# A change to a kernel

A Trainium2 kernel in Tile. Each change is traced through the code before it is run; then its result is given, and at the end why.

## The inputs

From the reference program:

~~~python
D_MODEL = 1024
BATCH = 1
SEQ = 1024
DEPTH = 2
DEC_BATCH = 8
DEC_SEQ = 4
PAST_LEN = 4096
PAGE_SIZE = 128
ATT_HEADS = 8
ATT_KV_HEADS = 2
HEAD_DIM = 64
GROUP = ATT_HEADS // ATT_KV_HEADS
ATT_WIDTH = ATT_HEADS * HEAD_DIM
KV_WIDTH = ATT_KV_HEADS * HEAD_DIM
WINDOW = 128
Q_BLOCK = 128
ROT_DIM = HEAD_DIM // 4
ROPE_THETA = 500000.0
HG_HEADS = 4
HG_DK = 128
HG_DV = 128
HG_KEY_WIDTH = HG_HEADS * HG_DK
HG_VAL_WIDTH = HG_HEADS * HG_DV
HG_CHUNK = 32
MIX_WIDTH = ATT_WIDTH + HG_VAL_WIDTH
IN_WIDTH = ATT_WIDTH + 2 * KV_WIDTH + 2 * HG_KEY_WIDTH + 2 * HG_VAL_WIDTH
D_FF = 4 * D_MODEL
EPS = 1e-6
kernel_name = 'hymba_swa_sink_hgrn2_decoder_step'
_drawn_inputs = setup_inputs
def setup_inputs(seed: int = 0) -> dict:
    key = jax.random.key(seed)
    ks = jax.random.split(key, 16)
    f32 = jnp.float32
    nrm = lambda k, shape: jax.random.normal(k, shape, dtype=f32)
    return {
        'x_prompt': nrm(ks[0], (BATCH, SEQ, D_MODEL)),
        'x_sample': nrm(ks[1], (DEC_BATCH, DEC_SEQ, D_MODEL)),
        'cache_k': nrm(ks[2], (DEPTH, DEC_BATCH, WINDOW, ATT_KV_HEADS, HEAD_DIM)),
        'cache_v': nrm(ks[3], (DEPTH, DEC_BATCH, WINDOW, ATT_KV_HEADS, HEAD_DIM)),
        'state_hgrn': 0.3 * nrm(ks[4], (DEPTH, DEC_BATCH, HG_HEADS, HG_DK, HG_DV)),
        'attn_norm': 1.0 + 0.02 * nrm(ks[5], (DEPTH, D_MODEL)),
        'w_in': nrm(ks[6], (DEPTH, D_MODEL, IN_WIDTH)) * D_MODEL ** -0.5,
        'att_sinks': 0.5 * nrm(ks[7], (DEPTH, ATT_HEADS)),
        'hgrn_lower_bounds': 0.1 * nrm(ks[8], (DEPTH, HG_KEY_WIDTH)),
        'hgrn_out_norm': 1.0 + 0.02 * nrm(ks[9], (DEPTH, HG_DV)),
        'w_o': nrm(ks[10], (DEPTH, MIX_WIDTH, D_MODEL)) * MIX_WIDTH ** -0.5,
        'mlp_norm': 1.0 + 0.02 * nrm(ks[11], (DEPTH, D_MODEL)),
        'w_up': nrm(ks[12], (DEPTH, D_MODEL, D_FF)) * D_MODEL ** -0.5,
        'w_down': nrm(ks[13], (DEPTH, D_FF, D_MODEL)) * D_FF ** -0.5,
        'final_norm': 1.0 + 0.02 * nrm(ks[14], (D_MODEL,)),
    }
def setup_inputs(seed=0):
    import zlib
    import numpy as np
    out = dict(_drawn_inputs(seed))
    spreads = {}
    factors = {'att_sinks': 148.734, 'hgrn_out_norm': 5.361, 'final_norm': 23.164, 'mlp_norm': 4.012}
    for name, (base, spread) in spreads.items():
        noise = np.random.default_rng([zlib.crc32(name.encode()), seed]).standard_normal(out[name].shape)
        drawn = base * np.exp(spread * noise) if base else spread * noise
        out[name] = __import__('jax').numpy.asarray(drawn.astype(out[name].dtype))
    for name, factor in factors.items():
        out[name] = (out[name] * factor).astype(out[name].dtype)
    return out
~~~

## The kernel

This version passes the check below. Parts that the changes do not touch are left out, as marked.

~~~python
import itertools
from contextlib import ExitStack
import concourse.bass as bass
import concourse.tile as tile
from concourse import mybir
from concourse._compat import with_exitstack
F32 = mybir.dt.float32
F32R = mybir.dt.float32r
U8 = mybir.dt.uint8
AF = mybir.ActivationFunctionType
ALU = mybir.AluOpType
AX = mybir.AxisListType
PSUM = bass.MemoryType.PSUM
P = 128
D = 1024
KD = D // P
NP = 1024
NS = 32
T = NP + NS
DEPTH = 2
NB = 8
DFF = 4096
IN_W = 2816
EPS = 1e-6
NEG = -1e30
HALF = [(0, 512), (512, 544)]
CHUNK = [[(0, 512)], [(0, 272), (272, 272)]]
LATENCY = 0.0
STEP = 0.1
SLACK = 6.0
TSW = 1.5
URGENT = 6.0
LP = 2
# ... lines 34 to 37 left out
LO = 0
PER = 1
KEY_E = 'V'
PRD_E = 'G'
QRY_E = 'V'
RAW = 3
E = mybir.EngineType
ENGINES = {E.PE, E.Activation, E.DVE, E.Pool, E.SP}
NPRE = 4
RP = 4
TAIL = [(0, (0, 512)), (1, (0, 352)), (1, (352, 192))]
# ... lines 49 to 54 stand in the diff
@with_exitstack
def tile_hybrid_step(
    ctx: ExitStack, tc: tile.TileContext,
    xt, ck, ckt, cv, st, an, mn, fn, win, wo, wu, wd, sinkb, srow, lbr, onr,
    ident_d, amask_d, smask_d, lmask_d, slmask_d, bmask_d, sel_d, cos_d, sin_d,
    yt, nkp, nvp, nsp, nks, nvs, nss,
):
    nc = tc.nc
    TE = nc.tensor
    clock, slack, port = [0.0], [0.0], [0.0]
# ... lines 65 to 73 stand in the diff
        return lo, lo + 1 + sum((c - 1) * d for d, c in rest), p, p + n
    def conflicts(x, write):
        a = state[key(x)] = [e for e in state.get(key(x), []) if e[1].end is None or e[1].end > clock[0]]
        lo, hi, p, q = extent(x)
        return [op for (l, h, r, t), op, w in a if (write or w) and l < hi and lo < h and r < q and p < t]
    def access(x, write, op):
        state.setdefault(key(x), []).append((extent(x), op, write))
    def ended(ops):
        return all(op.end is not None and op.end <= clock[0] for op in ops)
    def fresh(t, ring, bufs):
        r = rings.setdefault(ring, [])
        r.append(key(t[:, 0:1]))
        if len(r) > bufs:
            state[r[-1]] = [((0, 1 << 30, 0, P), op, False) for _, op, _ in state.get(r.pop(0), [])]
        return t
    def slot(ring, bufs, n=1):
        r = rings.get(ring, [])
        return all(ended(e[1] for e in state.get(k, [])) for k in r[:max(n - bufs + len(r), 0)])
    def there(x):
        return ended(op for _, op, w in state.get(key(x), []) if w)
    class Op:
        def __init__(self, eng, ins, outs, emit, cost, after=(), port=False):
            self.eng, self.emit, self.cost, self.end, self.port = eng, emit, cost, None, port
            self.prio, self.est, self.left, self.wake = clock[0] + slack[0], clock[0], 0, []
            self.seq = next(count)
            for op in {op for x in ins for op in conflicts(x, False)} | {
                    op for x in list(outs) + list(after) for op in conflicts(x, True)}:
                if op.end is None:
                    op.wake.append(self)
# ... lines 103 to 124 left out
    def advance(t):
        while True:
            first, eng = min(((max(e.at, min(op.est for op in e.ready)), i) for i, e in enumerate(engines) if e.ready),
# ... lines 128 to 130 left out
            eng = engines[eng]
            min((op for op in eng.ready if op.est <= first), key=lambda op: (op.prio + eng.extra(op), op.seq)).start(first)
    def drain(keys=None):
        while any(e.ready for e in engines) and (keys is None or any(
                op.end is None for k in keys for _, op, _ in state.get(k, []))):
            advance(advance(clock[0]))
    class Pool:
        def __init__(self, name, side="left"):
            self.guard = tc.tile_pool(name=name, bufs=1, reuse_waits="tile", side=side)
            self.pool, self.keys, self.used = self.guard.__enter__(), [], False
        def tile(self, *args, **kw):
            t = self.pool.tile(*args, **kw)
            self.keys.append(key(t[:, 0:1]))
            return t
# ... lines 145 to 189 left out
    V = Engine(nc.vector, lambda op, out, kw: 0.06 + cols(out if op != "tensor_reduce" else kw["in_"]) * (
        6.3e-3 if op == "reciprocal" else 0.7e-3 if op in ("tensor_scalar", "tensor_copy") else 1.05e-3), 0.13)
    S = Scalar(nc.scalar, act_cost, 0.14)
# ... lines 193 to 197 left out
    def dma(out, in_, after=()):
        own = lambda x: [x] if not x.tensor.name.startswith("o_") else []
        Op(DQ, own(in_), own(out), lambda: nc.sync.dma_start(out=out, in_=in_),
           lambda: 0.05 + cols(out) * out.shape[0] * 4 / 3.6e5, after).func = None
    const = ctx.enter_context(tc.tile_pool(name="const", bufs=1))
    wpool = ctx.enter_context(tc.tile_pool(name="wpool", bufs=2))
    act = ctx.enter_context(tc.tile_pool(name="act", bufs=16))
    psA = ctx.enter_context(tc.tile_pool(name="psA", bufs=2, space=PSUM))
    psM = ctx.enter_context(tc.tile_pool(name="psM", bufs=4, space=PSUM))
    dram = ctx.enter_context(tc.tile_pool(name="dram", bufs=1, space=bass.MemoryType.DRAM))
    ctx.enter_context(tc.manual_schedule(engines=ENGINES))
    def mx(name, own=False):
        tag, bufs = (name, 1) if own else ("mx", 4)
        return fresh(psM.tile([P, 512], F32, tag=tag, name=name, bufs=bufs), tag, bufs)
    def load_const(src, shape, name, dt=F32):
        t = const.tile(list(shape), dt, name=name)
        dma(out=t, in_=src)
        return t
    eps_t = const.tile([P, 1], F32, name="eps_t")
    V.memset(eps_t, EPS)
    qbd = const.tile([P, 2, 4, 2, 4, 4], F32, name="qbd")
    G.memset(qbd, 0.0)
    carry = const.tile([P, 4, P], F32, name="carry")
    ones_r = const.tile([P, P], F32R, name="ones_r")
    V.memset(carry[:, 0], 1.0)
    V.tensor_copy(out=ones_r, in_=carry[:, 0])
    ones = ones_r.bitcast(F32)
    rstd = [const.tile([P, n], F32, name=f"rstd{h}") for h, (_, n) in enumerate(HALF)]
    lmask = const.tile([P, 7 * 128], U8, name="lmask")
# ... lines 227 to 232 stand in the diff
    def tensor(t, out, ins, first, emit):
        wait = [op for x in ins for op in conflicts(x, False)] + (conflicts(out, True) if first else [])
        wait = [op for op in wait if not isinstance(op, Done)]
        while any(op.end is None for op in wait):
            advance(advance(clock[0]))
        clock[0] = max([op.end for op in wait] + [clock[0]]) + t
        advance(clock[0])
        emit()
        op = Done(clock[0] + 0.2 + LATENCY)
        for x in ins:
            access(x, False, op)
        access(out, True, op)
    def mm(out, lhsT, rhs, **kw):
        n, m = cols(rhs), out.shape[0]
        t = max(256, n) * 4.25e-4 + 0.0094 if rhs.dtype == F32R else max(
            0.224 * m / P, n * {64: 1.04e-3, 32: 0.58e-3}.get(m, 1.75e-3))
# ... lines 249 to 251 left out
    class Lane:
        def __init__(self, gens=(), banks=1, slack=0.0):
            self.q, self.done, self.need, self.banks, self.slack = list(gens), 0, [], banks, slack
        def add(self, gen):
            self.q.append(gen)
        def ready(self):
            return self.q and all(there(x) for x in self.need if x is not None) and slot("mx", 4, self.banks)
        def step(self):
            slack[0] = self.slack
            try:
                self.need = next(self.q[0]) or []
# ... lines 263 to 267 left out
    att, hg = Lane(banks=AB, slack=AS), Lane(banks=HB, slack=HS)
    tasks = []
    def spawn(gen):
        tasks.append(Lane([gen]))
        return tasks[-1]
    def run(dense):
        more = True
        while more or tasks or att.q or hg.q:
            t0 = clock[0]
            if more:
                try:
                    next(dense)
# ... lines 280 to 287 left out
                advance(clock[0])
    def view(t, offset, *dims):
        a = t[:, 0:1]
        return bass.AP(a.tensor, a.offset + offset, [list(a.ap[0])] + [list(d) for d in dims])
    def split(src, name, tag, pool, shape, scale=None):
        hi = fresh(pool.tile(shape, F32R, tag=tag, name=name + "h"), tag, 16)
        lo = fresh(pool.tile(shape, F32R, tag=tag, name=name + "l"), tag, 16)
        sc = 1.0 if scale is None else scale
        S.activation(out=hi, in_=src, func=AF.Identity, scale=sc)
        V.scalar_tensor_tensor(
            out=lo, in0=src, scalar=sc, in1=hi.bitcast(F32), op0=ALU.mult, op1=ALU.subtract)
# ... lines 299 to 336 stand in the diff
                    (V if o else G).tensor_tensor(out=lo, in0=raw[:, o:o + 512], in1=hi.bitcast(F32), op=ALU.subtract)
# ... lines 338 to 351 stand in the diff
    def bank(own=True):
        return fresh(psA.tile([P, 512], F32, tag="acc", name="acc"), "acc", 2) if own else mx("acc")
    def part(acc, w, x, k, o=0, n=512):
        for i, (a, b) in enumerate(((0, 0), (0, 1), (1, 0))):
            mm(acc[:, :n], w[k][a], x[k][b][:, o:o + n], start=(k == 0 and i == 0),
               stop=(k == len(w) - 1 and i == 2))
    def product(acc, w, x, o=0, n=512):
        for k in range(len(w)):
            part(acc, w, x, k, o, n)
            if k % PER == PER - 1 and k < len(w) - 1:
                yield
    def dense(w, x, chunk, evac, need=None, acc=None):
        o, n = chunk
        if acc is None:
            while not slot("acc", 2) and not (wide[0] and slot("mx", 4)):
                yield
            acc = bank(slot("acc", 2))
            yield from product(acc, w, x, o, n)
        while need is not None and not rstd_ok[need]:
            yield
        slack[0] = -URGENT
        evac(acc[:, :n], o, n)
        slack[0] = 0.0
        yield
    rstd_ok = [False, False]
    def reciprocal(x):
        n = x.shape[-1]
        for o in range(0, n, n // RP):
            V.reciprocal(out=x[:, o:o + n // RP], in_=x[:, o:o + n // RP])
    class Norm:
        def __init__(self, pool, h, chunks=None, ring=None, direct=0, share=False):
            self.h, self.chunks, self.direct, self.share = h, chunks or CHUNK[h], direct, share
            self.o, self.n = self.chunks[0][0], sum(n for _, n in self.chunks)
            self.ring = ring or (lambda name, bufs, dt=F32: fresh(
                pool.tile([P, 544], dt, tag=name, name=name, bufs=bufs), name, bufs))
            self.ss = []
            rstd_ok[h] = False
        def add(self, k, x):
            x = x[:, self.o:self.o + self.n]
            new = k < 2 or k >= KD + 1 - self.direct
            sq = (self.ring("ss", 2) if k < 2 else self.ring("tmp", 3))[:, :self.n]
            if self.share and k % 2:
                G.tensor_tensor(out=sq, in0=x, in1=x, op=ALU.mult)
            else:
                S.activation(out=sq, in_=x, func=AF.Square)
            if new:
                self.ss.append(sq)
            else:
                (V if k % 2 or self.share else G).tensor_tensor(out=self.ss[k % 2], in0=self.ss[k % 2], in1=sq, op=ALU.add)
        def finish(self):
            ss, h = self.ss, self.h
            if not self.direct:
                V.tensor_tensor(out=ss[1], in0=ss[0], in1=ss[1], op=ALU.add)
                hi, lo = (self.ring("tmp", 3, F32R)[:, :self.n] for _ in range(2))
                S.activation(out=hi, in_=ss[1], func=AF.Copy)
                V.tensor_tensor(out=lo, in0=ss[1], in1=hi.bitcast(F32), op=ALU.subtract)
                ss = [hi, lo]
            yield ss
            for o, n in self.chunks:
                ps = mx("ssp")
                for i, t in enumerate(ss):
                    mm(ps[:, :n], ones if self.direct else ones_r, t[:, o - self.o:o - self.o + n], start=(i == 0), stop=(i == len(ss) - 1))
                S.activation(out=rstd[h][:, o:o + n], in_=ps[:, :n], func=AF.Sqrt, scale=1.0 / D, bias=eps_t)
                reciprocal(rstd[h][:, o:o + n])
            rstd_ok[h] = True
    def make_xg(xt, g, h, k):
        return split(xt[k][h], f"xg{h}", f"A{h}", act, [P, HALF[h][1]], scale=g[:, k:k + 1])
    poolR = Pool("init", "right")
    W = Weights()
    for l in range(DEPTH):
        for h in range(2):
# ... lines 423 to 435 stand in the diff
    W.last = W.index[DEPTH - 1, "down", NG - 1, 0, 0]
    def x_tiles(pool):
        return [[pool.tile([P, n], F32, name=f"xT{k}_{h}", tag=f"xT{k}_{h}") for h, (_, n) in enumerate(HALF)]
                for k in range(KD)]
    poolR.used = True
    xT0 = x_tiles(poolR)
    def load_x(k, h):
        base, n = HALF[h]
        dma(out=xT0[k][h], in_=xt[k, :, base:base + n])
    an_t = load_const(an, [P, DEPTH, KD], "an_t")
    W.load(2, [lambda: load_x(0, 0)])
    load_x(1, 0)
    W.load(2, [lambda: load_x(2, 0)])
    W.reach(1, V)
    for k in range(3, KD):
        load_x(k, 0)
    W.load()
    W.reach(2)
    lb_in = load_const(lbr, [P, DEPTH, 4], "lb_in")
    ident = load_const(ident_d, [P, P], "ident")
    lm_t = poolR.tile([P, 7 * 128], F32, name="lm_t", tag="lm_t")
    dma(out=lm_t, in_=lmask_d)
    G.tensor_copy(out=lmask, in_=lm_t)
    on_t = load_const(onr, [P, DEPTH], "on_t")
    slack[0] = 10.0
    for k in range(KD):
        load_x(k, 1)
    amask = load_const(amask_d, [P, 6 * P], "amask")
    sink_t = load_const(sinkb, [P, DEPTH, 4, 2], "sink_t")
# ... lines 465 to 468 left out
    mn_t = load_const(mn, [P, DEPTH, KD], "mn_t")
    fn_t = load_const(fn, [P, KD], "fn_t")
    slm_t = poolR.tile([NS, 2, 16], F32, name="slm_t", tag="slm_t")
    dma(out=slm_t, in_=slmask_d)
    G.tensor_copy(out=slmask, in_=slm_t)
    slack[0] = 0.0
    nsink = const.tile([P, DEPTH, 4, 2], F32, name="nsink")
    V.tensor_scalar(out=nsink, in0=sink_t, scalar1=-1.0, scalar2=None, op0=ALU.mult)
    nsrow = const.tile([P, DEPTH], F32, name="nsrow")
    V.tensor_scalar(out=nsrow, in0=srow_t, scalar1=-1.0, scalar2=None, op0=ALU.mult)
# ... lines 479 to 482 left out
    V.tensor_tensor(out=pmx, in0=lb_in[:, 0, :], in1=lb_in[:, 1, :], op=ALU.max)
    for l in range(DEPTH):
        V.tensor_tensor(out=pe[:, l, :], in0=lb_in[:, l, :], in1=pmx, op=ALU.subtract)
    S.activation(out=pe, in_=pe, func=AF.Exp)
    V.tensor_tensor(out=pmx, in0=pe[:, 0, :], in1=pe[:, 1, :], op=ALU.add)
    V.reciprocal(out=pmx, in_=pmx)
    for l in range(DEPTH):
        V.tensor_tensor(out=pe[:, l, :], in0=pe[:, l, :], in1=pmx, op=ALU.mult)
    V.tensor_tensor(out=pmx, in0=pe[:, 0, :], in1=pe[:, 1, :], op=ALU.add)
    for l in range(DEPTH):
        cum = pe[:, 0, :] if l == 0 else pmx
        V.tensor_tensor(out=lb[:, l, :], in0=cum, in1=pe[:, 0, :], op=ALU.subtract)
    V.tensor_scalar(out=lb, in0=lb, scalar1=0.0, scalar2=None, op0=ALU.max)
    V.tensor_scalar(out=om, in0=lb, scalar1=-1.0, scalar2=1.0, op0=ALU.mult, op1=ALU.add)
    def start(xg, tH):
        ring = lambda name, bufs: tH({"ss": "mixH", "tmp": "gt"}[name], 2)
        pre = [bank(b < 2) for b in range(NPRE)]
        def operands(h):
            for k in range(KD):
                if h:
                    yield [xT0[k][h]]
                    slack[0] = 10.0
                xg[h].append(make_xg(xT0, an_t[:, 0], h, k))
                if h == 0:
                    if k == 0:
                        norm = Norm(None, h, ring=ring, direct=1, share=True)
                    norm.add(k, xT0[k][h])
                slack[0] = 0.0
            if h:
                while not rstd_ok[0]:
                    yield
                norm = Norm(None, h, ring=ring, direct=1, share=True)
                slack[0] = 10.0
                for k in range(KD):
                    norm.add(k, xT0[k][h])
                slack[0] = 0.0
                poolR.used = False
# ... lines 520 to 526 stand in the diff
        spawn(wait(need, first))
        spawn(second)
        for b in range(2, NPRE):
            yield from product(pre[b], W.get((0, 0, *ORDER[0][b])), xg[0])
            yield
        return pre
    def wait(need, gen):
        yield need
        yield from gen
    def mixer(l, xg, pre, before):
        poolH, poolA = Pool(f"hg{l}"), None
        att0, hg0 = att.done, hg.done
        def tile_of(pool):
            def t(tag, bufs=1, shape=None, name=None, dt=F32):
                return fresh(pool().tile(shape or [P, 544], dt, tag=tag, name=name or tag, bufs=bufs), tag, bufs)
# ... lines 542 to 544 left out
        if l == 0:
            pre = yield from start(xg, tH)
        mixhl = [[None] * KD, [None] * KD]
        spilled, free = [[], []], [False, False]
        def split_mix(k, h, t):
            n = HALF[h][1]
            mixhl[h][k] = split(t[:, :n], f"mx{h}", f"A{h}", act, [P, n])
        samples = []
        def load_mix(k, h):
            base, n = HALF[h]
            t = tH("mixH", 2, name="mixL")
            dma(out=t[:, :n], in_=mixd[l][k, :, base:base + n], after=samples if h == 1 and k < 4 else ())
            split_mix(k, h, t)
        def spill_mix(k, h, t, n):
            base = HALF[h][0]
# ... lines 560 to 575 left out
        def attention(h, m, q):
# ... lines 577 to 579 left out
            def scores(cc):
# ... lines 581 to 584 left out
                banks = [mx("sps").rearrange("p (c s) -> p c s", c=2) for _ in range(2)]
# ... lines 586 to 593 left out
                for j, sps in enumerate(banks):
                    p_ = tA("pr", 4, [P, 2, 256])
                    pr.append(p_)
                    for i, lo in enumerate(lows):
                        V.tensor_tensor_reduce(
                            out=p_[:, i, lo:], in0=sps[:, i, lo:],
                            in1=view(amask, (2 * cc + (3 - cc) * i) * P + lo, [1, 256 - lo]),
                            scale=0.125, scalar=NEG, op0=ALU.add, op1=ALU.max, accum_out=mxs[:, j, i:i + 1])
# ... lines 602 to 725 left out
        def hgrn(h, hd, s):
            base, n = HALF[h]
# ... lines 728 to 804 left out
            kt = tH("kt", 1, [P, 4, P])
# ... lines 806 to 820 left out
            ss = tH("S", 1, [P, 4, P])
# ... lines 822 to 886 left out
        for h in range(2):
            base, n = HALF[h]
# ... lines 889 to 968 left out
            for i, (kind, m) in enumerate(ORDER[h]):
# ... lines 970 to 984 left out
                def ev(ps, o, w):
                    V.tensor_tensor(out=z[:, o:o + w], in0=ps, in1=rstd[h][:, o:o + w], op=ALU.mult)
# ... lines 987 to 1027 left out
                elif kind == "h":
# ... lines 1029 to 1031 left out
                    def chain(h=h, m=m, s=s):
                        yield [s["q"], s["k"]]
                        yield from hgrn(h, m, s)
                    hg.add(chain())
                elif kind == "i":
                    zuse[-1] = spawn(hv_work(z, s))
                elif kind == "g":
                    gt = tH("gt", 2)
                    S.activation(out=gt[:, :n], in_=z[:, :n], func=AF.Sigmoid)
                    V.scalar_tensor_tensor(out=gt[:, :n], in0=z[:, :n], scalar=on_t[:, l:l + 1], in1=gt[:, :n],
                                           op0=ALU.mult, op1=ALU.mult)
                    s["gt"] = gt
            set_free(h)
        def finish_att():
            while att.done - att0 < 8:
                yield
            poolA.close()
        def finish_hg():
            while hg.done - hg0 < 8 or states[-1].q:
                yield
            poolH.close()
        def half1_done():
            while None in mixhl[0]:
                yield
        return finish_att, finish_hg, half1_done, mixhl
    def main():
        xg, pre, before = [[], []], [], poolR
        for l in range(DEPTH):
            finish_att, finish_hg, half1_done, mixhl = yield from mixer(l, xg, pre, before)
            yield from half1_done()
            pre = []
            while len(pre) < 2 and att.done < 8 * l + 8:
# ... lines 1064 to 1070 stand in the diff
            xT = x_tiles(poolX)
            ldt = lambda: fresh(poolX.tile([P, 544], F32, tag="tmp", name="xl", bufs=1), "xl", 1)
            wide[0] = False
# ... lines 1074 to 1080 stand in the diff
                    for m in range(KD):
                        while len(got) <= m:
                            yield
                        norm.add(m, got[m])
# ... lines 1085 to 1091 stand in the diff
                    def ev(ps, o, w_):
                        V.tensor_tensor(out=xT[m][h][:, o:o + w_], in0=ps, in1=xl[:, o:o + w_], op=ALU.add)
# ... lines 1094 to 1132 stand in the diff
                if last and l == DEPTH - 1:
                    order = [(0, m, hc) for hc in TAIL for m in range(KD)]
                    W.split_last()
                elif last:
                    order = [(i, m, hc) for i in range(2) for m in range(KD) for hc in cs if hc[0] == i]
                for rep, m, (h, chunk) in order:
                    base, n = HALF[h]
# ... lines 1140 to 1147 stand in the diff
            def after(h, chunk, m):
                o, n = chunk
                c = slice(o, o + n)
                if l < DEPTH - 1:
# ... lines 1152 to 1158 stand in the diff
                    base, n = HALF[h]
                    dma(out=xd[l + 1][m, :, base:base + n], in_=xT[m][h])
                    if m == KD - 1:
                        spawn(norms[h].finish())
# ... lines 1163 to 1169 stand in the diff
                    yield from norm.finish()
                    slack[0] = 4.0 if i < 2 else 0.0
                    t0, per = HALF[h][0] + o, 544 // n
                    for k0 in range(0, KD, per):
                        ks = range(k0, min(k0 + per, KD))
                        y = fresh(act.tile([P, 544], F32, tag="A1", name="y"), "A1", 16)
                        for j, k in enumerate(ks):
                            yk = y[:, j * n:(j + 1) * n]
                            if k % 3 == 1:
                                G.tensor_tensor(out=yk, in0=xT[k][h][:, c], in1=rstd[h][:, c], op=ALU.mult)
                            else:
                                V.scalar_tensor_tensor(out=yk, in0=xT[k][h][:, c], scalar=fn_t[:, k:k + 1],
                                                       in1=rstd[h][:, c], op0=ALU.mult, op1=ALU.mult)
                        dma(out=yt[k0:ks[-1] + 1, :, t0:t0 + n].rearrange("k p t -> p k t"),
                            in_=y[:, 0:len(ks) * n].rearrange("p (k t) -> p k t", t=n))
                    slack[0] = 0.0
                if m % 3 == 1:
# ... lines 1187 to 1205 stand in the diff
                yield from product(pre[0], W.get((l + 1, 0, *ORDER[0][0])), xg[0])
                yield
            while tasks or poolU.busy():
                yield
            poolU.close()
        poolX.close()
    run(main())
    drain()
def _order():
    import numpy as np
    p = np.arange(1024).reshape(2, 4, 128)
    return np.concatenate([p[:, :2], p[:, 2:, ::-1]], axis=1).reshape(-1)
def _constants():
# ... lines 1219 to 1222 left out
    own, rev = np.where(c <= r, 0.0, NEG), np.where(c >= r, 0.0, NEG)
    nr, rn = np.where(c + r >= 127, 0.0, NEG), np.where(c + r <= 127, 0.0, NEG)
    amask = np.concatenate([rn, own, nr, rev, own, rev], axis=1).astype(f)
# ... lines 1226 to 1228 left out
    for g in range(2):
        ok = (new // 4 == row_b + 4 * g) & (new % 4 <= row_t)
        sm.append(np.concatenate([np.where(c >= row_t, 0.0, NEG), np.where(ok, 0.0, NEG)], axis=1))
    smask = np.stack(sm, axis=1).astype(f)
    lm = np.zeros((128, 7, 2, 64), f)
    for i, L in enumerate(LEVELS):
# ... lines 1235 to 1254 left out
    return dict(ident=np.eye(128, dtype=f), amask=amask, smask=smask, lmask=lm.reshape(128, -1), slmask=slm, bmask=bm, sel=sel, cos=cos, sin=sin)
def kernel(**inputs):
# ... lines 1257 to 1263 left out
    for kind, m in ORDER[0]:
# ... lines 1265 to 1298 left out
    got = _run(nc, [arrays], core_ids=[0]).results[0]
# ... lines 1300 to 1308 left out
~~~

## The check

Each version is built for the chip and then run in the instruction-level simulator with its race detector on. The run must end, and the outputs must be finite and agree with the reference within bounds. A version can fail by a data race, a semaphore race, a deadlock, NaN or inf, wrong values, a read of memory that it has not written, or a refusal by the build. The simulator fills memory that was never written with NaN and refuses most reads of bytes that still belong to an earlier tile. Tile gives a tile its slot at its first write; tiles of one tag take their slots in the order in which the code first writes them, while other ready work may be reordered; a deadlock over slots is found when the kernel is built.

## Change 1, to the kernel above

~~~diff
--- before.py
+++ after.py
@@ -49,6 +49,8 @@
 LEVELS = [1, 2, 4, 8, 16, 32, 64]
 SWAP = [*range(8, 16), *range(8), *range(16, 32)]
 FG = 4
+WINO = [("A11", "B11"), ("S3", "T3"), ("S2", "T2"), ("A12", "B21"), ("S1", "T1"), ("S4", "B22"), ("A22", "T4")]
+MORD = [0, 4, 1, 5, 2, 6, 3, 7]
 NG = DFF // (P * FG)
 UNIT = KD * P
 ORDER = [[('f', 0), ('h', 0), ('i', 0), ('k', 0), ('v', 0), ('q', 0), ('f', 1), ('g', 0), ('h', 1), ('i', 1), ('q', 1), ('g', 1), ('q', 2), ('f', 2), ('h', 2), ('i', 2), ('q', 3), ('g', 2), ('f', 3), ('h', 3), ('i', 3), ('g', 3)], [('k', 0), ('v', 0), ('i', 0), ('q', 0), ('f', 0), ('h', 0), ('g', 0), ('q', 1), ('f', 1), ('h', 1), ('q', 2), ('i', 1), ('g', 1), ('f', 2), ('q', 3), ('h', 2), ('g', 2), ('i', 2), ('f', 3), ('h', 3), ('g', 3), ('i', 3)]]
@@ -65,9 +67,9 @@
     state, rings, engines, count = {}, {}, [], itertools.count()
     def key(x):
         n = x.tensor.name
-        return (n, x.offset) if n.startswith(("xd", "mixd")) else n
+        return (n, x.offset) if n.startswith(("xd", "mixd", "ud")) else n
     def extent(x):
-        if x.tensor.name.startswith(("xd", "mixd")):
+        if x.tensor.name.startswith(("xd", "mixd", "ud")):
             return 0, 1, 0, 1
         (step, n), rest = x.ap[0], x.ap[1:]
         lo, p = x.offset % step, x.offset // step
@@ -227,6 +229,7 @@
     slmask = const.tile([NS, 2, 16], U8, name="slmask")
     xd = [xt] + [dram.tile([KD, P, T], F32, name=f"xd{l}") for l in range(1, DEPTH)]
     mixd = [dram.tile([KD, P, T], F32, name=f"mixd{l}") for l in range(DEPTH)]
+    ud = [dram.tile([DFF // P, P, T], F32, name=f"ud{l}") for l in range(DEPTH)]
     class Done:
         def __init__(self, end):
             self.end = end
@@ -299,38 +302,69 @@
         return hi, lo
     class Weights:
         def __init__(self):
-            self.src, self.index, self.raw, self.parts = [], {}, [], []
-            self.last = 1 << 30
+            self.src, self.raw, self.until, self.units, self.index, self.parts = [], [], [], [], {}, []
+            self.last, self.s2 = 1 << 30, None
         def add(self, key, src, kt):
-            self.index[key] = len(self.src)
-            self.src.append((src, kt))
+            self.index[key] = len(self.units)
+            self.until.append(len(self.units))
+            self.units.append((2, kt, [len(self.src)]))
+            self.src.append(src)
+        def add_pair(self, key, *srcs):
+            n = len(self.units)
+            for i, (piece, *_) in enumerate(WINO):
+                self.index[(*key, i)] = n + i
+                self.units.append((1, piece, [len(self.src), len(self.src) + 1]))
+            self.until += [n + 5, n + 6]
+            self.src += srcs
         def load(self, cut=1, then=()):
             raw = fresh(wpool.tile([P, UNIT], F32, tag="wraw", name="wraw", bufs=RAW), "wraw", RAW)
-            n, src = UNIT // cut, self.src[len(self.raw)][0]
+            n, src = UNIT // cut, self.src[len(self.raw)]
             self.raw.append(raw)
             for i in range(cut):
                 dma(out=raw[:, i * n:(i + 1) * n], in_=src[:, i * n:(i + 1) * n])
                 for f in then[i:i + 1]:
                     f()
+        def may_load(self):
+            i = len(self.raw)
+            return i < len(self.src) and (i < RAW or self.until[i - RAW] < len(self.parts))
         def split(self, eng):
             j = len(self.parts)
-            raw, kt = self.raw[j], self.src[j][1]
-            hi, lo = (fresh(wpool.tile([P, UNIT], F32R, tag=t, name=t, bufs=3), t, 3) for t in ("whi", "wlo"))
-            n = UNIT // kt
-            self.parts.append([(hi[:, k * n:(k + 1) * n], lo[:, k * n:(k + 1) * n]) for k in range(kt)])
+            _, kind, raws = self.units[j]
             slack[0] = SLACK if j > NPRE else 0.0
-            for n, f in ((UNIT // 2 if j < 2 else UNIT, lambda c: S.activation(out=hi[:, c], in_=raw[:, c], func=AF.Copy)),
-                         (UNIT // LP, lambda c: eng.tensor_tensor(out=lo[:, c], in0=raw[:, c],
-                                                                  in1=hi[:, c].bitcast(F32), op=ALU.subtract))):
-                for o in range(0, UNIT, n):
-                    f(slice(o, o + n))
+            tiles = lambda: [fresh(wpool.tile([P, 512], F32R, tag=t, name=t, bufs=6), t, 6) for t in ("whi", "wlo")]
+            def two(hi, lo, x):
+                S.activation(out=hi, in_=x, func=AF.Copy)
+                eng.tensor_tensor(out=lo, in0=x, in1=hi.bitcast(F32), op=ALU.subtract)
+            if isinstance(kind, str):
+                a11, a12, a21, a22 = (self.raw[r][:, o:o + 512] for r in raws for o in (0, 512))
+                hi, lo = tiles()
+                combine = lambda out, x, y, op=ALU.subtract: eng.tensor_tensor(out=out, in0=x, in1=y, op=op)
+                if kind == "S3":
+                    combine(a21, a11, a21)
+                elif kind == "S2":
+                    self.s2 = fresh(wpool.tile([P, 512], F32, tag="ws", name="ws", bufs=1), "ws", 1)
+                    combine(self.s2, a22, a21)
+                elif kind == "S1":
+                    combine(a11, self.s2, a11, ALU.add)
+                elif kind == "S4":
+                    combine(a12, a12, self.s2)
+                two(hi, lo, dict(S3=a21, S2=self.s2, S4=a12, A12=a12, A22=a22).get(kind, a11))
+                self.parts.append([(hi[:, c:c + P], lo[:, c:c + P]) for c in range(0, 512, P)])
+            else:
+                n, parts = UNIT // kind, []
+                for o in range(0, UNIT, 512):
+                    hi, lo = tiles()
+                    two(hi, lo, self.raw[raws[0]][:, o:o + 512])
+                    parts += [(hi[:, c:c + n], lo[:, c:c + n]) for c in range(0, 512, n)]
+                self.parts.append(parts)
             slack[0] = 0.0
         def split_last(self):
             n = UNIT // FG
-            while len(self.parts) < len(self.src):
-                if len(self.raw) == len(self.parts):
+            while len(self.parts) < len(self.units):
+                r = self.units[len(self.parts)][2][0]
+                if len(self.raw) == r:
                     self.load()
-                raw, parts = self.raw[len(self.parts)], []
+                raw, parts = self.raw[r], []
                 for o in range(0, UNIT, 512):
                     hi, lo = (fresh(act.tile([P, 512], F32R, tag="A0", name="wl"), "A0", 16) for _ in range(2))
                     S.activation(out=hi, in_=raw[:, o:o + 512], func=AF.Copy)
@@ -338,14 +372,18 @@
                     parts += [(hi[:, c:c + n], lo[:, c:c + n]) for c in range(0, 512, n)]
                 self.parts.append(parts)
         def reach(self, j, eng=V):
-            while len(self.parts) <= min(j, self.last - 1, len(self.src) - 1):
-                while len(self.raw) <= len(self.parts):
+            while len(self.parts) <= min(j, self.last - 1, len(self.units) - 1):
+                while len(self.raw) <= self.units[len(self.parts)][2][-1]:
                     self.load()
                 self.split(eng)
-        def get(self, key, b=0, ahead=2):
+        def get(self, key, b=0, room=6, oldest=None):
             j = self.index[key]
-            self.reach(j + ahead)
-            while len(self.raw) < min(len(self.parts) + RAW, len(self.src)):
+            i, n = j if oldest is None else oldest, 0
+            while i < len(self.units) and n + self.units[i][0] <= room:
+                n += self.units[i][0]
+                i += 1
+            self.reach(i - 1)
+            while self.may_load():
                 self.load()
             return [tuple(t[:, b * P:(b + 1) * P] for t in p) for p in self.parts[j]]
     wide = [False]
@@ -423,13 +461,11 @@
             for kind, m in ORDER[h]:
                 W.add((l, h, kind, m), win[l, ORDER[0].index((kind, m))], KD)
         for h in range(2):
-            for m in range(KD):
+            for m in MORD:
                 W.add((l, h, "o", m), wo[l, m], KD)
-        f = 0
+        for p in range(NG * FG // 2):
+            W.add_pair((l, "up", p), wu[l, 2 * p], wu[l, 2 * p + 1])
         for g in range(NG):
-            while f < min((g + 1) * FG + 1, NG * FG):
-                W.add((l, "up", f), wu[l, f], KD)
-                f += 1
             for rep in range(2 if g == NG - 1 and l < DEPTH - 1 else 1):
                 for u in range(4):
                     W.add((l, "down", g, rep, u), wd[l, g, u], FG)
@@ -520,7 +556,7 @@
             yield from norm.finish()
         first, second = operands(0), operands(1)
         need = next(first)
-        ws = [W.get((0, 0, *ORDER[0][b]), 0, 1) for b in range(2)]
+        ws = [W.get((0, 0, *ORDER[0][b]), 0, 4) for b in range(2)]
         for k in range(KD):
             for b in range(2):
                 part(pre[b], ws[b], xg[0], k)
@@ -1064,7 +1100,7 @@
                 while not slot("acc", 2):
                     yield
                 pre.append(bank())
-                yield from product(pre[-1], W.get((l, 0, "o", len(pre) - 1)), mixhl[0])
+                yield from product(pre[-1], W.get((l, 0, "o", MORD[len(pre) - 1])), mixhl[0])
                 yield
             yield from finish_att()
             poolX = Pool(f"x{l}", "right")
@@ -1074,7 +1110,7 @@
             xg2 = []
             def o_proj(h):
                 base, n = HALF[h]
-                norm, got = Norm(poolU, h) if h else None, []
+                norm, got = Norm(poolU, h, ring=uring) if h else None, []
                 def late():
                     while not rstd_ok[0]:
                         yield
@@ -1085,7 +1121,7 @@
                     yield from norm.finish()
                 if h:
                     spawn(late())
-                for m in range(KD):
+                for m in MORD:
                     w = W.get((l, h, "o", m))
                     xl = ldt()
                     dma(out=xl[:, :n], in_=xd[l][m, :, base:base + n])
@@ -1094,39 +1130,154 @@
                     for chunk in CHUNK[h]:
                         yield from dense(w, mixhl[h], chunk, ev, None, pre.pop(0) if pre else None)
                     got.append(xT[m][h])
+                    if h and m >= 4:
+                        sums(1, m - 4)
                 if h:
-                    xg2.append([make_xg(xT, mn_t[:, l], h, k) for k in range(KD)])
+                    more_sums(1)
+            wino = [{}, {}]
+            tsum = {}
+            def slots(h, names, tag, bufs, pool):
+                n = HALF[h][1]
+                for t in names:
+                    wino[h][t] = [fresh(pool.tile([P, n], F32R, tag=f"{tag}{h}", name=f"x{h}{t}", bufs=bufs), f"{tag}{h}", bufs)
+                                  for _ in range(4)]
+            def operand(h, t):
+                c = HALF[h][1] // 2
+                return [(x[:, 0:c], x[:, c:2 * c]) for x in wino[h][t]]
+            def two(h, t, k, src, scale=None):
+                hi, lo = operand(h, t)[k]
+                if scale is None:
+                    S.activation(out=hi, in_=src, func=AF.Copy)
+                    V.tensor_tensor(out=lo, in0=src, in1=hi.bitcast(F32), op=ALU.subtract)
+                else:
+                    S.activation(out=hi, in_=src, func=AF.Identity, scale=scale)
+                    V.scalar_tensor_tensor(out=lo, in0=src, scalar=scale, in1=hi.bitcast(F32), op0=ALU.mult, op1=ALU.subtract)
+            def gain(k):
+                return mn_t[:, l, k:k + 1]
+            def quarters(h, k):
+                c = HALF[h][1] // 2
+                return [xT[j][h][:, o:o + c] for j in (k, k + 4) for o in (0, c)]
+            def sums(h, k):
+                if not k:
+                    slots(h, ("B11", "T3", "T2"), "B", 12, poolU)
+                c = HALF[h][1] // 2
+                x11, x12, x21, x22 = quarters(h, k)
+                two(h, "B11", k, x11, gain(k))
+                if k % 2 == 0:
+                    tsum[h] = fresh(poolU.tile([P, 544], F32, tag="ts", name="ts", bufs=3), "ts", 3)
+                t1 = tsum[h, k] = tsum[h][:, k % 2 * 272:k % 2 * 272 + c]
+                V.tensor_tensor(out=t1, in0=x12, in1=x11, op=ALU.subtract)
+                S.activation(out=t1, in_=t1, func=AF.Identity, scale=gain(k))
+                b12 = utile("p1")[:, :c]
+                S.activation(out=b12, in_=x12, func=AF.Identity, scale=gain(k))
+                for t, y, f in (("T3", b12, b12), ("T2", t1, utile("U2")[:, :c])):
+                    V.scalar_tensor_tensor(out=f, in0=x22, scalar=gain(k + 4), in1=y, op0=ALU.mult, op1=ALU.subtract)
+                    two(h, t, k, f)
+            def more_sums(h):
+                slots(h, ("B21", "T1", "B22", "T4"), "A", 16, act)
+                for k in range(4):
+                    two(h, "B21", k, quarters(h, k)[2], gain(k + 4))
+                for k in range(4):
+                    two(h, "T1", k, tsum[h, k])
+                for k in range(4):
+                    two(h, "B22", k, quarters(h, k)[3], gain(k + 4))
+                for k in range(4):
+                    _, _, x21, x22 = quarters(h, k)
+                    f = ldt()[:, :x21.shape[-1]]
+                    V.tensor_tensor(out=f, in0=x21, in1=x22, op=ALU.subtract)
+                    V.scalar_tensor_tensor(out=f, in0=f, scalar=gain(k + 4), in1=tsum[h, k], op0=ALU.mult, op1=ALU.add)
+                    two(h, "T4", k, f)
+            def utile(t, dt=F32):
+                return fresh(poolU.tile([P, 544], dt, tag=t, name=t, bufs=1), t, 1)
+            turn = dict(ss=itertools.cycle(("u12", "u22")), tmp=itertools.cycle(("u11", "u21")))
+            def uring(name, bufs, dt=F32):
+                return utile(next(turn[name]), dt)
             yield from o_proj(0)
             yield from finish_hg()
             poolU = Pool(f"mlp{l}")
-            norm = Norm(poolU, 0)
-            xg2.append([])
-            for k in range(KD):
-                xg2[0].append(make_xg(xT, mn_t[:, l], 0, k))
-                norm.add(k, xT[k][0])
+            norm = Norm(poolU, 0, ring=uring)
+            for k in range(4):
+                sums(0, k)
+                for m in (k, k + 4):
+                    norm.add(2 * k + (m > k), xT[m][0])
             spawn(norm.finish())
+            more_sums(0)
             yield from o_proj(1)
-            wide[0] = True
             us = {}
-            def up(i, hs=(0, 1)):
-                if i not in us:
-                    us[i] = tuple(fresh(poolU.tile([P, T], F32R, tag=t, name=t, bufs=5), t, 5) for t in ("uh", "ul"))
-                uh, ul = us[i]
-                w = W.get((l, "up", i), 0, 1 if i < 2 else 2)
-                for h in hs:
-                    base, n = HALF[h]
-                    def ev(ps, o, w_):
-                        c = slice(base + o, base + o + w_)
-                        r = fresh(poolU.tile([P, 544], F32, tag="tmp", name="ur", bufs=3), "tmp", 3)[:, :w_]
-                        V.scalar_tensor_tensor(out=r, in0=ps, scalar=0.0, in1=rstd[h][:, o:o + w_],
-                                               op0=ALU.max, op1=ALU.mult)
-                        S.activation(out=r, in_=r, func=AF.Square)
-                        S.activation(out=uh[:, c], in_=r, func=AF.Copy)
-                        V.tensor_tensor(out=ul[:, c], in0=r, in1=uh[:, c].bitcast(F32), op=ALU.subtract)
-                    for chunk in CHUNK[h]:
-                        yield from dense(w, xg2[h], chunk, ev, h)
+            def load_u(f):
+                tag, bufs, pool = ("A", 16, act) if (f + 8) % 14 < 8 else ("B", 12, poolU)
+                us[f] = []
+                slack[0] = SLACK
+                for h, (base, n) in enumerate(HALF):
+                    hi, lo = (fresh(pool.tile([P, n], F32R, tag=f"{tag}{h}", name=f"u{p}", bufs=bufs), f"{tag}{h}", bufs)
+                              for p in "hl")
+                    r = fresh(poolU.tile([P, 544], F32, tag="ts", name="ur", bufs=3), "ts", 3)[:, :n]
+                    dma(out=r, in_=ud[l][f, :, base:base + n], after=[ud[l][f, :, base + n // 2:base + n]])
+                    V.scalar_tensor_tensor(out=r, in0=r, scalar=0.0, in1=rstd[h], op0=ALU.max, op1=ALU.mult)
+                    S.activation(out=r, in_=r, func=AF.Square)
+                    S.activation(out=hi, in_=r, func=AF.Copy)
+                    V.tensor_tensor(out=lo, in0=r, in1=hi.bitcast(F32), op=ALU.subtract)
+                    us[f].append((hi, lo))
+                slack[0] = 0.0
+            def up():
+                pairs = NG * FG // 2
+                steps = [(0, h, i) for h, i in [(0, i) for i in range(6)] + [(1, 0), (1, 1), (1, 2), (0, 6)] + [
+                    (1, i) for i in range(3, 7)]]
+                steps += [(p, h, i) for p in range(1, pairs) for i in range(7) for h in range(2)]
+                units = [W.index[l, "up", p, i] for p, _, i in steps]
+                banks, tiles = {}, {}
+                for n, (p, h, i) in enumerate(steps):
+                    base, width = HALF[h]
+                    c = width // 2
+                    w, x = W.get((l, "up", p, i), oldest=min(units[n:n + 20])), operand(h, WINO[i][1])
+                    own = "hops" if h else "aops"
+                    while not (slot(own, 1) if i == 1 else slot("acc", 2) or slot("mx", 4)):
+                        yield
+                    acc = mx(own, 1) if i == 1 else bank(slot("acc", 2))
+                    acc = banks[h, i] = acc[:, :c]
+                    for k in range(4):
+                        part(acc, w, x, k, 0, c)
+                        if k < 3:
+                            yield
+                    def tile_(t):
+                        if (p, t) not in tiles:
+                            tiles[p, t] = utile(t)
+                        return tiles[p, t][:, 272 * h:272 * h + c]
+                    def add(t, ps, y):
+                        V.tensor_tensor(out=tile_(t), in0=ps, in1=tile_(y), op=ALU.add)
+                    def put(t):
+                        o = (int(t[2]) - 1) * c
+                        dma(out=ud[l][2 * p + int(t[1]) - 1, :, base + o:base + o + c], in_=tile_(t))
+                    while i >= 2 and not rstd_ok[1]:
+                        yield
+                    slack[0] = -URGENT
+                    if i == 0:
+                        S.activation(out=tile_("p1"), in_=acc, func=AF.Copy)
+                    elif i == 2:
+                        add("U2", acc, "p1")
+                        add("u21", banks[h, 1], "U2")
+                    elif i == 3:
+                        add("u11", acc, "p1")
+                        put("u11")
+                    elif i == 4:
+                        add("u12", acc, "U2")
+                        add("u22", acc, "u21")
+                        put("u22")
+                    elif i == 5:
+                        add("u12", acc, "u12")
+                        put("u12")
+                    elif i == 6:
+                        add("u21", acc, "u21")
+                        put("u21")
+                    slack[0] = 0.0
+                    if p == pairs - 1 and h == 1 and i < 3:
+                        load_u(2 * i)
+                        load_u(2 * i + 1)
+                    yield
             def down(g):
                 last = g == NG - 1
+                while len(us) < min(FG * g + 14, NG * FG):
+                    load_u(len(us))
                 xu = [us[g * FG + i] for i in range(FG)]
                 cs = [(h, c) for h in range(2) for c in CHUNK[h]]
                 order = [(0, m, hc) for m in range(KD) for hc in cs]
@@ -1140,8 +1291,7 @@
                     w = W.get((l, "down", g, rep, m // 2), m % 2)
                     def ev(ps, o, w_):
                         V.tensor_tensor(out=xT[m][h][:, o:o + w_], in0=xT[m][h][:, o:o + w_], in1=ps, op=ALU.add)
-                    x = [(uh[:, base:base + n], ul[:, base:base + n]) for uh, ul in xu]
-                    yield from dense(w, x, chunk, ev)
+                    yield from dense(w, [u[h] for u in xu], chunk, ev)
                     if last:
                         after(h, chunk, m)
             norms = {}
@@ -1152,7 +1302,7 @@
                     if o + n < HALF[h][1]:
                         return
                     if m == 0:
-                        norms[h] = Norm(poolU, h)
+                        norms[h] = Norm(poolU, h, ring=uring)
                         xg[h] = []
                     xg[h].append(make_xg(xT, an_t[:, l + 1], h, m))
                     norms[h].add(m, xT[m][h])
@@ -1163,7 +1313,7 @@
                     return
                 i = TAIL.index((h, chunk))
                 if m == 0:
-                    norms[i] = Norm(poolU, h, [chunk], direct=3 if i == 2 else 0, ring=None if i < 2 else (
+                    norms[i] = Norm(poolU, h, [chunk], direct=3 if i == 2 else 0, ring=uring if i < 2 else (
                         lambda name, bufs: fresh(act.tile([P, 544], F32, tag="A1", name=name), "A1", 16)))
                 norms[i].add(m, xT[m][h])
                 def fin(norm):
@@ -1187,19 +1337,10 @@
                     S.activation(out=xT[m][h][:, c], in_=xT[m][h][:, c], func=AF.Identity, scale=fn_t[:, m:m + 1])
                 if m == KD - 1:
                     spawn(fin(norms[i]))
-            yield from up(0, (0,))
-            yield from up(1, (0,))
-            yield from up(0, (1,))
-            yield from up(1, (1,))
-            for i in range(2, FG):
-                yield from up(i)
+            yield from up()
+            wide[0] = True
             for g in range(NG):
-                if g < NG - 1:
-                    yield from up((g + 1) * FG)
                 yield from down(g)
-                if g < NG - 1:
-                    for i in range(1, FG):
-                        yield from up((g + 1) * FG + i)
             wide[0] = False
             if l < DEPTH - 1:
                 pre, before = [bank()], poolX
~~~

### Trace

1. Hunks in order.
 - Constants `WINO` and `MORD` are added.
 - `key`/`extent` also treat `ud*` by offset; a DRAM tile `ud{l}` of [32, P, 1056] is added.
 - `Weights` is rewritten: units separate from sources, `whi`/`wlo` as 6 slots of [P,512], a `ws` tile, raw tiles combined in place.
 - "o" weights go in `MORD` order, "up" weights as 16 pairs; `start` passes room 4.
 - The MLP is rewritten: `sums`, `more_sums`, tags `B0/B1`, `ts`, `p1`, `U2`, `u11..u22`; PSUM tags `hops`/`aops`; `up()` stores to `ud`, `load_u` reads it back.
 - Norms use `uring`.

2. Is the seven-product algebra right? `raws` yields a11, a12 (first f tile, k halves) and a21, a22. S3 = a11−a21; S2 = a22−S3 = A21+A22−A11; S1 = S2+a11 = A21+A22; S4 = a12−S2. A12 is split at piece 3, before piece 5 overwrites it; A11 at piece 0, before piece 4 does. On the data side T1 = (x12−x11)g, T3 = B22−B12, T2 = B22−T1. T4 is coded as (x21−x22)g + T1, which is minus the usual T4.

3. Does the evacuation match that sign? U2 = P6+p1; u21 = P7+U2; u11 = p1+P(A12·B21); u12 = U2+P5, then +P3; u22 = P5+u21. Finally `add("u21", acc, "u21")` adds A22·(−T4), which is the required subtraction. `put` maps u12 to row 2p, offset c, and u21 to row 2p+1, offset 0. The products agree with C11, C12, C21 and C22. The omitted `rstd` is applied in `load_u` after the max, so the values are right.

4. Are weight tiles overwritten while live? Ordinary units take 2 of 6 slots, pieces take 1. At steps 0 to 6 of `up`, `min(units[n:n+20])` is piece 0, so pieces 0..5 exist. Step 7 is (1,1): oldest is 1 and piece 6 replaces piece 0, last used at step 6. Step 9 is (0,6): oldest is 3, reach 3..8, which includes 6. At the last piece 1+2+2=5 fits. For `start`, room 4 gives units 0,1 then 1,2: six tiles, with 0 and 1 both live. Every window holds its oldest reader.

5. Are raw tiles dropped early? `until += [n + 5, n + 6]`: a12 is last read by S4 (n+5), a22 by A22 (n+6). Forced loading of a pair's sources s, s+1 evicts s−3, s−2, all of whose units precede. `ws` has one slot; S4 of a pair is created before the next pair's S2. `split_last` indexes `units[...][2][0]`, so pairs do not shift its count.

6. Activation rings. B holds B11, T3, T2 (12 tiles). At p=15, h=1, i=0 `load_u(0)`, `load_u(1)` take B11's four tiles per half, both halves' matmuls having been emitted; i=1 and i=2 do the same for T3 and T2. Then f=6..13 go to A (14%14=0 up to 21%14=7), after `up` ended. `down(g)` loads below 4g+14, so f−14 < 4g is already consumed. f=28..31 give 8..11, hence B, which leaves A0 to `split_last`. f=24..27 in A were read by `down(6)`.

7. Small tiles. `ts` has 3 slots: two for h=0, two for h=1; the fourth evicts one whose last reader, `more_sums(0)`, came before `o_proj(1)`. `p1`/`U2` in `sums` finish before `up`. Could norm 1, still running as a task, lose its `u` tiles to `up`? `while i >= 2 and not rstd_ok[1]: yield` holds the first use of `u21`. Norm 1 itself waits on `rstd_ok[0]` in `late`.

8. At the last `down`, norm h=0's `hi` sits in `u11`, and norm h=1 claims `u11` at its k=2. By then three output tiles of two chunks each have run, with yields in which the finish task can advance. The run loop's body is partly left out; the distance closes it in practice rather than by an explicit wait.

9. DRAM order. `put` writes keys (row, base) and (row, base+c). `load_u` reads key (row, base) and names `ud[l][f, :, base + n // 2:base + n]` in `after`, so both halves are waited for. Same-queue order is not relied on.

10. PSUM. `acc` 2, `mx` 4, `hops` 1 and `aops` 1 make 8 banks. The other users of `hops` and `aops` stand in left-out lines. Piece 1's bank is kept until piece 2 reads it, and its next use is guarded by `slot(own, 1)`. While `up` waits for norm 1 only its own bank and the current one are held, so `ssp` can get an `mx` bank. Outputs of 256 or 272 columns fit a bank. Each VectorE `add` has one PSUM input.

11. Operands: hi/lo parts are written into F32R tiles by ScalarE and VectorE, in `split_last` some `lo` parts by GpSimd; GpSimd gets no PSUM operand. `MORD` agrees in the weight order, the `pre` list and `o_proj`, and `sums(1, m - 4)` runs after both m−4 and m exist.

12. Space, in bytes per partition, during the MLP. `act` 32768+34816 = 67584. `wpool` 12288+24576+2048 = 38912. `poolX` 33792+2176 = 35968. `poolU` 24576+26112+6528+13056 = 70272. The sum is 212736 before `const`. The printed constants (qbd 1024, carry 2048, ones 512, rstd 4224, lmask 896, ident 512, amask 3072 and small ones) add about 13000, giving about 225.7 KB.

13. Against which limit? The Trainium skill gives 224 KiB active (229376) and about 208 KiB (212992) once the software descriptor scratch is reserved. With the scratch reserved the total is over; without it about 3.6 KB remains for unseen constants. The printed DMA wrapper issues only from `nc.sync`, which needs no software ring, but how the build sets the scratch is in the left-out lines. The MLP total rose by 19200 (17152 in `poolU`, 2048 in `wpool`). This remains the one open question.

14. Weighing: no ordering, slot or value fault survives. The riskiest new access is the `ud` round trip, closed by `after=[ud[l][f, :, base + n // 2:base + n]]`. The chief remaining danger is a refusal for space, which depends on the unseen scratch setting. The forecast is a pass, with H the main alternative.

Verdict before the run: it passes the check (chance of passing: 66 in 100).

### Result

The version passed the check.

## Why change 1 passed

A near version deadlocked:

~~~text
DeadlockException: Deadlock detected!
Tile u21_6297 (needed by I-6339, InstTensorTensor from kernel.py::167) is waiting for a slot of tag 'u21' (without tag= or offset=, a tile's tag is its name) of pool 'mlp0' (bufs=1); all of that tag's slots are held by u21_6236.
If the tiles on a line above must be live at the same time, raise bufs= for their tag or give some of them another tag.
  line 1434, in kernel: with tile.TileContext(nc) as tc:
~~~

From that version to this one:

~~~diff
--- before.py
+++ after.py
@@ -1231,7 +1231,9 @@
                     c = width // 2
                     w, x = W.get((l, "up", p, i), oldest=min(units[n:n + 20])), operand(h, WINO[i][1])
-                    while not slot("acc", 2) and not slot("mx", 4):
+                    own = "hops" if h else "aops"
+                    while not (slot(own, 1) if i == 1 else slot("acc", 2) or slot("mx", 4)):
                         yield
-                    acc = banks[h, i] = bank(slot("acc", 2))[:, :c]
+                    acc = mx(own, 1) if i == 1 else bank(slot("acc", 2))
+                    acc = banks[h, i] = acc[:, :c]
                     for k in range(4):
                         part(acc, w, x, k, 0, c)
@@ -1247,4 +1249,6 @@
                         o = (int(t[2]) - 1) * c
                         dma(out=ud[l][2 * p + int(t[1]) - 1, :, base + o:base + o + c], in_=tile_(t))
+                    while i >= 2 and not rstd_ok[1]:
+                        yield
                     slack[0] = -URGENT
                     if i == 0:
~~~

The easiest place to break was the single-slot tag `u21`. Two users meet in it as `up()` starts: norm 1 through `uring`, whose `tmp` ring alternates `u11` and `u21`, and `up()` through `utile(t)`. In `up()`, pair 0's tile is written at piece 2, read again at piece 4, and updated and stored at piece 6.

Norm 1 runs as a spawned task. It takes six `tmp` tiles for k = 2 to 7, then `hi` in `u11` and `lo` in `u21`. The lines `while i >= 2 and not rstd_ok[1]:` and `yield` hold `up()` back from `U2`, `u21`, `u11`, `u12` and `u22` until norm 1's `finish` has set `rstd_ok[1]`, so the two lifetimes do not interleave.

The near version lacks those lines, and its message names this tag: `u21_6297` waits for a slot held by `u21_6236` in `mlp0` (bufs=1). I-6339 is a tensor_tensor, and so is the first write both of `up()`'s tile and of norm 1's `lo`. In either order the holder still has accesses to come when the other tile's first write is reached. The other lines of the diff give piece 1 its own PSUM bank (`hops`, `aops`); they do not touch `u21`, and no run shown separates them from the guard. The rule comes from the message: one slot cannot serve two tiles that are live at once. The build stopped, so nothing reached a chip.

The trace in hindsight. The forecast was right. Step 7 decided it: it asked whether norm 1 could lose its tiles to `up()` and quoted the guard that the near version lacks. Step 14 nevertheless ranked the `ud` round trip as the riskiest access. One step, 8, is false in part.

Step 8 is incomplete: at the last `down`, norm 1 first reuses `u12` at k = 0, before `u11` at k = 2, so in layer 0 only one output tile of two chunks separates it from norm 0's end. In the last layer the order follows `TAIL`, with one chunk per output tile, so step 8's "two chunks each" is false there and the distance is one output tile of one chunk. The pass shows that this sufficed in that build.

Step 12 recounts to 212736, and the listed constants to 12288 before small ones. The pass settles step 13's space doubt. Steps 8, 10 and 13 rested partly on left-out lines.

To carry over. When a change lets a concurrent task and the main path share single-slot tags, list each user's first write and last read, and find the explicit wait that keeps the lifetimes apart.
